# A change to a kernel

A Trainium2 kernel in Tile for eight cores. Each change is traced through the code before it is run; then its result is given, and at the end why.

## The inputs

From the reference program:

~~~python
D_MODEL = 1024
BATCH = 1
SEQ = 2048
DEPTH = 1
N_ATTN_HEADS = 4
ATTN_HEAD_DIM = 64
ATTN_V_DIM = 2 * ATTN_HEAD_DIM
ATTN_WIDTH = N_ATTN_HEADS * ATTN_V_DIM
LRU_WIDTH = D_MODEL - ATTN_WIDTH
LRU_BLOCKS = 8
LRU_BLOCK_DIM = LRU_WIDTH // LRU_BLOCKS
LRU_CONV_WIDTH = 4
LRU_CONV_LEFT = 2
LRU_C = 8.0
N_DIRECTIONS = 2
IN_WIDTH = 3 * ATTN_WIDTH + 2 * LRU_WIDTH
D_FF = 2816
FFN_CONV_WIDTH = 3
FFN_CONV_LEFT = (FFN_CONV_WIDTH - 1) // 2
Q_BLOCK = 128
NORM_EPS = 1e-6
kernel_name = "hymba_diffattn_rglru_convglu_encoder"
_drawn_inputs = setup_float32
def setup_float32(seed: int = 0) -> dict:
    key = jax.random.key(0)
    ks = jax.random.split(key, 24)
    f32 = jnp.float32
    def nrm(k, shape, scale):
        return jax.random.normal(k, shape, f32) * scale
    a0 = jax.random.uniform(ks[12], (DEPTH, N_DIRECTIONS, LRU_WIDTH), f32, 0.9, 0.999)
    s0 = a0 ** (1.0 / LRU_C)
    lru_lambda = jnp.log(s0) - jnp.log1p(-s0)
    return {
        "x": jax.random.normal(ks[0], (BATCH, SEQ, D_MODEL), f32),
        "attn_norm_g": 1.0 + nrm(ks[1], (DEPTH, D_MODEL), 0.02),
        "w_in": nrm(ks[2], (DEPTH, D_MODEL, IN_WIDTH), D_MODEL ** -0.5),
        "lambda_q1": nrm(ks[3], (DEPTH, ATTN_HEAD_DIM), 0.1),
        "lambda_k1": nrm(ks[4], (DEPTH, ATTN_HEAD_DIM), 0.1),
        "lambda_q2": nrm(ks[5], (DEPTH, ATTN_HEAD_DIM), 0.1),
        "lambda_k2": nrm(ks[6], (DEPTH, ATTN_HEAD_DIM), 0.1),
        "subln_g": 1.0 + nrm(ks[7], (DEPTH, ATTN_V_DIM), 0.02),
        "lru_conv_w": nrm(ks[8], (DEPTH, LRU_CONV_WIDTH, LRU_WIDTH), LRU_CONV_WIDTH ** -0.5),
        "lru_conv_b": nrm(ks[9], (DEPTH, LRU_WIDTH), 0.02),
        "lru_w_a": nrm(ks[10], (DEPTH, N_DIRECTIONS, LRU_BLOCKS, LRU_BLOCK_DIM, LRU_BLOCK_DIM), LRU_BLOCK_DIM ** -0.5),
        "lru_b_a": nrm(ks[11], (DEPTH, N_DIRECTIONS, LRU_WIDTH), 0.1),
        "lru_w_x": nrm(ks[13], (DEPTH, N_DIRECTIONS, LRU_BLOCKS, LRU_BLOCK_DIM, LRU_BLOCK_DIM), LRU_BLOCK_DIM ** -0.5),
        "lru_b_x": nrm(ks[14], (DEPTH, N_DIRECTIONS, LRU_WIDTH), 0.1),
        "lru_lambda": lru_lambda,
        "w_out": nrm(ks[15], (DEPTH, D_MODEL, D_MODEL), D_MODEL ** -0.5),
        "ffn_norm_g": 1.0 + nrm(ks[16], (DEPTH, D_MODEL), 0.02),
        "w_up": nrm(ks[17], (DEPTH, D_MODEL, 2 * D_FF), D_MODEL ** -0.5),
        "ffn_conv_w": nrm(ks[18], (DEPTH, FFN_CONV_WIDTH, 2 * D_FF), FFN_CONV_WIDTH ** -0.5),
        "ffn_conv_b": nrm(ks[19], (DEPTH, 2 * D_FF), 0.02),
        "w_down": nrm(ks[20], (DEPTH, D_FF, D_MODEL), D_FF ** -0.5),
        "final_norm_g": 1.0 + nrm(ks[21], (D_MODEL,), 0.02),
    }
def setup_float32(seed=0):
    import zlib
    import numpy as np
    out = dict(_drawn_inputs(seed))
    spreads = {}
    factors = {'lambda_q1': 3.932,
     'lambda_k1': 2.854,
     'lambda_q2': 8.0,
     'subln_g': 5.196,
     'lru_b_a': 5.804,
     'lru_b_x': 4.545,
     'ffn_norm_g': 4.282,
     'ffn_conv_b': 4.373,
     'final_norm_g': 2.746}
    for name, (base, spread) in spreads.items():
        noise = np.random.default_rng([zlib.crc32(name.encode()), seed]).standard_normal(out[name].shape)
        drawn = base * np.exp(spread * noise) if base else spread * noise
        out[name] = __import__('jax').numpy.asarray(drawn.astype(out[name].dtype))
    for name, factor in factors.items():
        out[name] = (out[name] * factor).astype(out[name].dtype)
    return out
def setup_inputs():
    return {k: jnp.asarray(v).astype(jnp.bfloat16) for k, v in setup_float32(0).items()}
~~~

## The kernel

This version passes the check below. Parts that the changes do not touch are left out, as marked.

~~~python
import numpy as np
import ml_dtypes
import concourse.bass as bass
import concourse.tile as tile
from concourse.kernels.custom_comms.operand import get_peer_info
from concourse.libnrt import ArmIdentity
from concourse import mybir
BF = mybir.dt.bfloat16
F32 = mybir.dt.float32
AF = mybir.ActivationFunctionType
ALU = mybir.AluOpType
AX = mybir.AxisListType
GROUPS = [list(range(8))]
EPS = 1e-6
D = 1024
S = 2048
DFF = 2816
KB = 1024
def input_shard_spec():
    ch = ("core_a", "core_b", "hbm")
    return {
        "x": (None, ch, None),
        "lru_conv_w": (None, None, ch),
        "lru_conv_b": (None, ch),
        "lru_w_a": (None, None, ch, None, None),
        "lru_b_a": (None, None, ch),
        "lru_w_x": (None, None, ch, None, None),
        "lru_b_x": (None, None, ch),
        "lru_lambda": (None, None, ch),
    }
# ... lines 31 to 34 left out
    one, zero = np.ones(S), np.zeros(S)
    aug = np.zeros((8, 3, 5, S), np.float32)
    corr = np.zeros((8, 128, 128), np.float32)
# ... lines 38 to 46 left out
        corr[r] = -2.0 * c * np.maximum(j - i, 0)
        sc[r] = [1.0 - r % 2, -(r % 2), 0.0 if r == 0 else 1.0, 0.0 if r == 7 else 1.0]
    return aug.astype(bf), corr.astype(bf), sc
def kernel(tc, ins, outs):
    nc = tc.nc
    with tc.tile_pool(name="sb", bufs=1) as sb, tc.tile_pool(
        name="ps", bufs=1, space=bass.MemoryType.PSUM
    ) as ps:
        ET = mybir.EngineType
        with tc.manual_schedule(engines={ET.PE, ET.Activation, ET.DVE, ET.Pool, ET.SP}):
            _body(tc, nc, ins, outs, sb, ps)
def _body(tc, nc, ins, outs, sb, ps):
    pe, act, dve, pool, sp = nc.tensor, nc.scalar, nc.vector, nc.gpsimd, nc.sync
    cnt = [0]
    def T(shape, dt, off, name):
        cnt[0] += 1
        n = f"{name}_{cnt[0]}"
        return sb.tile(shape, dt, offset=off, name=n, tag=n)
    def P(shape, bank, name, dt=F32):
        cnt[0] += 1
        n = f"{name}_{cnt[0]}"
        return ps.tile(shape, dt, offset=bank * 2048, name=n, tag=n)
    cur = [0]
    def C(shape, dt, name):
        size = int(np.prod(shape[1:])) * (2 if dt == BF else 4)
        size = (size + 31) // 32 * 32
        t = T(shape, dt, cur[0], name)
        cur[0] += size
        return t
# ... lines 76 to 81 left out
    rowmax_d = nc.dram_tensor("rowmax", [16, 128], BF)
    halo_d = nc.dram_tensor("halo_rows", [8, 2, D], BF)
    ident_t = C([128, 128], BF, "ident")
    corr_t = C([128, 128], BF, "corr")
    ident, corr = ident_t[:], corr_t[:]
    ident2t = C([128, 64], BF, "ident2t")
    eps = C([128, 2], F32, "eps")
# ... lines 89 to 93 left out
    gsub = C([128, 1], BF, "gsub")
    gsub32 = C([128, 1], F32, "gsub32")
    gfin = C([128, 512], BF, "gfin")
    cwr = C([44, 4, 128], BF, "cwr")
# ... lines 98 to 100 left out
    kk = C([128, 6], F32, "kk")
    wga = C([128, 2, 64], BF, "wga")
    wgx = C([128, 2, 64], BF, "wgx")
    dg = C([128, 2, 128], BF, "dg")
    lq = C([128, 4, 64], BF, "lq")
    lp = C([128, 2, 64], F32, "lp")
    ls = C([128, 4], F32, "ls")
    fac = C([128, 1], F32, "fac")
    ssq = C([128, 4], F32, "ssq")
    mhalf = C([128, 4], F32, "mhalf")
    half = C([128, 1], F32, "half")
    rs = C([128, 16], F32, "rs")
    rso = C([128, 8], F32, "rso")
    fss = C([128, 8], F32, "fss")
    ones2 = C([128, 2], BF, "ones2")
    nmx = C([128, 2], BF, "nmx")
    gd = C([1, 4], F32, "gd")
    flag = C([1, 1], mybir.dt.int32, "flag")
    mxb = C([128, 16], F32, "mxb")
    nmax = C([128, 16], BF, "nmax")
    nmaxT = C([16, 128], BF, "nmaxT")
    fin_ss = C([128, 8], F32, "fin_ss")
    hcol = C([128, 8, 2], BF, "hcol")
    O_WOUT = 9 * KB
    assert cur[0] <= O_WOUT, cur[0]
    O_WUP = O_WOUT + 16 * KB
    O_WDN = O_WUP + 88 * KB
    O_R = O_WDN + 44 * KB
    cur[0] = O_R
    rQ = C([128, 8, 512], BF, "rQ")
    QR = C([128, 8, 256], BF, "QR")
    V = C([128, 16, 129], BF, "V")
    O_PT = cur[0]
    cur[0] += 6 * KB
    oS = [C([128, 8, 128], BF, "oS") for _ in range(2)]
    O_CS = cur[0]
    cS = [C([128, 8, 128], BF, "cS") for _ in range(2)]
    yr = C([128, 4, 256], BF, "yr")
    O_YSD = cur[0]
# ... lines 140 to 144 left out
    O_TMP = cur[0]
# ... lines 146 to 158 left out
    act.dma_start(out=lpar[:, 7:8], in_=ins["lru_lambda"].rearrange("o d c -> (d c) o"))
    act.dma_start(out=ident, in_=id_d[:, :])
    for t in range(2):
        sp.dma_start(out=xm[:, t, :], in_=x[0, t * 128 : (t + 1) * 128, :])
    sp.dma_start(out=gatt[:], in_=ins["attn_norm_g"][0, :].rearrange("(k p) -> p k", p=128))
    def load_win(c0, n):
        sp.dma_start(
            out=win[:, :, c0 : c0 + n], in_=w_in[0, :, c0 : c0 + n].rearrange("(k p) c -> p k c", p=128)
        )
    for c0 in (1536, 1792, 2048, 2304):
        load_win(c0, 256)
    sp.dma_start(out=wga[0:64], in_=ins["lru_w_a"][0, :, 0].rearrange("d i j -> i d j"))
    sp.dma_start(out=wgx[64:128], in_=ins["lru_w_x"][0, :, 0].rearrange("d i j -> i d j"))
    for c0 in (0, 512):
        load_win(c0, 256)
    for i, nm in enumerate(("lambda_q1", "lambda_k1", "lambda_q2", "lambda_k2")):
        sp.dma_start(out=lq[:, i, :], in_=ins[nm][:, :].to_broadcast([128, 64]))
    for d in range(2):
        pool.dma_start(out=lpar[64 * d : 64 * d + 64, 0:4], in_=ins["lru_conv_w"][0].rearrange("t c -> c t"))
        pool.dma_start(out=lpar[64 * d : 64 * d + 64, 4:5], in_=ins["lru_conv_b"].rearrange("o c -> c o"))
    pool.dma_start(out=lpar[:, 5:6], in_=ins["lru_b_a"].rearrange("o d c -> (d c) o"))
    pool.dma_start(out=lpar[:, 6:7], in_=ins["lru_b_x"].rearrange("o d c -> (d c) o"))
    warm = T([128, 512], BF, O_TMP, "warm")
    dve.memset(warm[:], 0.0)
    dve.memset(eps[:, 0:1], EPS)
    dve.memset(mhalf[:], -0.5)
    dve.memset(half[:], 0.5)
    xr = T([128, S + 4], BF, O_WDN, "xr")
    dve.memset(xr[64:128, 0:1], 0.0)
    dve.memset(xr[64:128, S + 1 : S + 4], 0.0)
    dve.memset(rQ[64:128].bitcast(mybir.dt.uint32), 0)
    dve.memset(QR[64:128].bitcast(mybir.dt.uint32), 0)
    dve.memset(ones2[:], 0.0)
    dve.memset(ones2[0:64, 0:1], 1.0)
    dve.memset(ones2[64:128, 1:2], 1.0)
    def warmup(n, bank=7):
        pw = P([128, 512], bank, "pwarm")
        for _ in range(n):
            pe.matmul(pw[:], warm[:, 0:128], warm[:], start=True, stop=True)
    warmup(16)
    def rstd(ap, eps=EPS):
        if eps:
            pool.tensor_scalar(ap, ap, eps, None, ALU.add)
        pool.tensor_tensor(ap, ap, mhalf[:, 0 : ap.shape[1]], ALU.pow)
    act.activation(junk[:, 0, :], xm[:, 0, :], AF.Square, scale=D**-0.5, accum_out=ssq[:, 0:1])
    dve.tensor_tensor_reduce(
        junk[:, 1, :], xm[:, 1, :], xm[:, 1, :], 1.0 / D, EPS, ALU.mult, ALU.add, ssq[:, 1:2]
    )
    dve.tensor_copy(gatt32[:], gatt[:])
    rstd(ssq[:, 0:1])
    rstd(ssq[:, 1:2], 0.0)
    for t in range(2):
        dve.tensor_scalar(xs[:, t, :], xm[:, t, :], ssq[:, t : t + 1], None, ALU.mult)
    for t in range(2):
        tp = [P([128, 4, 128], 2 * t + e, "tp", BF) for e in range(2)]
        for e in range(2):
            for k in range(4):
                pe.transpose(tp[e][:, k, :], xs[:, t, (4 * e + k) * 128 : (4 * e + k + 1) * 128], ident)
        for k in range(4):
            for e in range(2):
                dst, g = hT[:, 4 * e + k, t * 128 : (t + 1) * 128], gatt32[:, 4 * e + k : 4 * e + k + 1]
                if e:
                    act.activation(dst, tp[e][:, k, :], AF.Copy, scale=g)
                else:
                    dve.tensor_scalar(dst, tp[e][:, k, :], g, None, ALU.mult)
    dve.tensor_copy(kk[:, 0:1], lpar[:, 7:8])
    act.activation(kk[:, 1:2], kk[:, 0:1], AF.Abs)
    act.activation(kk[:, 1:2], kk[:, 1:2], AF.Exp, scale=-1.0)
    act.activation(kk[:, 1:2], kk[:, 1:2], AF.Ln, bias=1.0)
    warmup(4)
    dve.memset(xr[0:64, 0:2], 0.0)
    dve.memset(xr[0:64, S + 2 : S + 4], 0.0)
    dve.memset(sV[:, :, :, 128:129], 1.0)
    dve.tensor_scalar(kk[:, 2:3], kk[:, 0:1], -1.0, 0.0, ALU.mult, ALU.max)
    dve.tensor_tensor(kk[:, 3:4], kk[:, 1:2], kk[:, 2:3], ALU.add)
    dve.tensor_scalar(kk[:, 4:5], kk[:, 3:4], -4.0, None, ALU.mult)
    dve.tensor_scalar(kk[:, 5:6], kk[:, 3:4], 4.0, None, ALU.mult)
    kneg, kpos = kk[:, 4:5], kk[:, 5:6]
    nbk = [0]
    def proj(c0, name):
        nbk[0] += 1
        pg = P([128, 256], 4 + nbk[0] % 4, name)
        for k in range(8):
            pe.matmul(pg[:], win[:, k, c0 : c0 + 128], hT[:, k, :], start=k == 0, stop=k == 7)
        return pg
    def proj_q(m):
        pg = proj(128 * m, "pq")
        for e in range(2):
            dve.tensor_copy(sQ[:, 2 * m + e, 0:256], pg[64 * e : 64 * e + 64, :])
    def proj_k(m):
        pg = proj(512 + 128 * m, "pk")
        for e in range(2):
            dst, src = sQ[:, 2 * m + e, 256:512], pg[64 * e : 64 * e + 64, :]
            if m == 3:
                dve.tensor_copy(dst, src)
            else:
                act.copy(dst, src)
    def proj_v(t, e, eng):
        pv = P([128, 2, 128], (0, 1, 6, 7)[2 * t + e], "pv")
        for k in range(8):
# ... lines 259 to 262 left out
        dst = sV[:, 4 * e : 4 * e + 4, t, 0:128].rearrange("p (i c) n -> p i c n", c=2)
        src = pv[:].rearrange("p i (o n) -> p i o n", o=1).to_broadcast([128, 2, 2, 128])
        if eng is act:
            act.copy(dst, src)
        else:
            dve.tensor_copy(dst, src)
    def alltoall(dst, src, pattern="R p S c -> S p R c", **kw):
        with tc.collective(replica_groups=GROUPS, shared_outs=[dst], sems=1) as cc:
            (recv,) = cc.sems
            cc.remote_dma_broadcast_einops(dst, src, remote_sem=recv, rearrange=pattern, **kw)
            cc.wait_inc(recv, 16, acquire=[dst])
    xcb = T([128, S], BF, O_WDN + 5 * KB, "xcb")
    th_i = T([128, S], BF, O_WDN + 17 * KB, "th_i")
# ... lines 276 to 279 left out
    def conv(c):
        px = P([128, 512], (0, 1, 7, 4)[c], "px")
        for t in range(2):
            o = c * 512 + 2 * t
            pe.matmul(px[:], dg[:, t, :], xr[:, o : o + 512], start=t == 0, stop=t == 1)
        dve.tensor_scalar(xcb[:, c * 512 : c * 512 + 512], px[:], lpar32[:, 4:5], None, ALU.add)
    def half(t, p):
        return t[:, p * 1024 : (p + 1) * 1024]
# ... lines 288 to 303 left out
    def gates_exp(p):
        act.activation(half(aa, p), prs[p], AF.Exp, bias=kneg, scale=kneg)
        act.activation(half(tau, p), prs[p], AF.Tanh, bias=kpos, scale=kpos)
    def gates_sq(p, eng):
        eng.tensor_tensor(half(uu, p), half(aa, p), half(aa, p), ALU.mult)
    def gates_x(p):
        dve.scalar_tensor_tensor(half(th_i, p), half(th_i, p), 1.0, half(xcb, p), ALU.add, ALU.mult)
    def gates_c2(p):
        dve.scalar_tensor_tensor(half(tau, p), half(uu, p), 1.0, half(tau, p), ALU.add, ALU.mult)
    def lru_sqrt():
        act.activation(tau[:], tau[:], AF.Sqrt, scale=0.25)
    def lru_u():
        for p in range(2):
            dve.tensor_tensor(half(uu, p), half(tau, p), half(th_i, p), ALU.mult)
# ... lines 318 to 322 left out
    for c0 in (256, 768):
# ... lines 324 to 346 left out
    for c0 in (1024, 1280):
# ... lines 348 to 387 left out
    dve.tensor_scalar(ls[:, 1:2], ls[:, 0:1], 0.2, None, ALU.add)
    dve.scalar_tensor_tensor(fac[:], ls[:, 1:2], sct[:, 1:2], sct[:, 0:1], ALU.mult, ALU.add)
    sp.dma_start(out=gffn[:], in_=ins["ffn_norm_g"][0, :].rearrange("(k p) -> p k", p=128))
    sp.dma_start(out=gsub[:], in_=ins["subln_g"].rearrange("o p -> p o"))
# ... lines 392 to 400 left out
    w_out = ins["w_out"]
    pool.tensor_copy(wout[0:1, 0, 0:1], V[0:1, 0, 0:1])
    for f in range(4):
        sp.dma_start(out=wout[:, f, :], in_=w_out[0, 128 * f : 128 * f + 128, :])
# ... lines 405 to 409 left out
    wup = [T([128, 2, 2 * DFF], BF, O_WUP + 22 * KB * q, "wup") for q in range(4)]
    wdn = [T([128, D], BF, O_WDN + 2 * KB * f, "wdn") for f in range(22)]
    def load_wup(i, after):
        k, h = i // 2, i % 2
        dst = wup[k // 2][:, k % 2, h * DFF : (h + 1) * DFF]
        pool.tensor_copy(dst[0:1, 0:1], after)
        sp.dma_start(out=dst, in_=ins["w_up"][0, k * 128 : k * 128 + 128, h * DFF : (h + 1) * DFF])
    def load_wdn(f, after):
        dst = wdn[f][:]
        pool.tensor_copy(dst[0:1, 0:1], after)
        sp.dma_start(out=dst, in_=ins["w_down"][0, f * 128 : f * 128 + 128, :])
    steps = [(par, hf, jp) for par in range(2) for hf in range(2) for jp in range(8)]
    pts, pos = {}, {}
    def scores(g, again=False, slot=None):
        par, hf, jp = steps[g]
        blocks = [par + 2 * (4 * hf + b) for b in range(4)]
        ts = slice(par * 128, par * 128 + 128)
        qv = [rQ[:, 4 * hf : 4 * hf + 4, ts], QR[:, 4 * hf : 4 * hf + 4, ts]]
        s = P([128, 2, 512], 4 * (1 - g % 2), "s")
        for jj in range(2):
            j = 2 * jp + jj
            kt = rQ[:, jp, 256 + jj * 128 : 384 + jj * 128]
            nr = sum(1 for b in blocks if b < j)
            dia = j in blocks
            if nr:
                pe.matmul(
                    s[:, jj, 0 : nr * 128], kt, qv[1][:, 0:nr, :], start=True, stop=True, skip_group_check=True
                )
            if nr < 4:
                pe.matmul(
                    s[:, jj, nr * 128 : 512], kt, qv[0][:, nr:4, :], start=True, stop=not dia,
                    skip_group_check=True,
                )
            if dia:
                pe.matmul(
                    s[:, jj, nr * 128 : nr * 128 + 128], ident, corr, start=False, stop=True,
                    skip_group_check=True,
                )
        pt = pts[g] if again else T([128, 2, 512], BF, O_PT + 2 * KB * (g % 3 if slot is None else slot), "pt")
        act.activation(pt[:], s[:], AF.Exp, scale=0.125)
        pts[g] = pt
    def pv(g):
        par, hf, jp = steps[g]
        if jp == 0 and g // 8 not in pos:
            pos[g // 8] = [P([128, 2, 129], 6 + b, "po") for b in range(2)]
        po = pos[g // 8]
        for b2 in range(2):
            for jj in range(2):
                j = 2 * jp + jj
                for e in range(2):
                    b = 2 * b2 + e
                    pe.matmul(
                        po[b2][:, e, :], pts[g][:, jj, b * 128 : (b + 1) * 128], V[:, j, :],
                        start=j == 0 and e == 0, stop=j == 15, skip_group_check=True,
                    )
        if jp == 7:
            g0 = (g // 8) * 4
            last = g == 31
            pc = T([128, 4, 129], F32, O_TMP, "pc")
            if not last:
                dve.tensor_copy(pc[:, 0:2, :], po[0][:])
                act.copy(pc[:, 2:4, :], po[1][:])
            for b in range(2):
                src = po[b] if last else pc[:, 2 * b : 2 * b + 2, :]
                r2 = rs[:, g0 + 2 * b : g0 + 2 * b + 2]
                dve.reciprocal(r2, src[:, :, 128:129])
                dve.tensor_scalar(r2, r2, fac[:, 0:1], None, ALU.mult)
                for e in range(2):
                    c = 2 * b + e
                    dve.tensor_scalar(
                        oS[par][:, 4 * hf + c, :], src[:, e, 0:128], rs[:, g0 + c : g0 + c + 1], None, ALU.mult
                    )
    WUP_STEPS = (0, 2, 3, 5, 6, 8, 9, 11, 17, 18, 20, 21, 23, 24, 26, 27)
    def attn(g0, g1, fill):
        for g in range(g0, g1):
            if g + 1 < 32:
                scores(g + 1)
            if g in WUP_STEPS:
                load_wup(WUP_STEPS.index(g), pts[g][0:1, 0, 0:1])
            pv(g)
            for fn in fill.get(g, ()):
                fn()
    def lru_scan(h):
        hs, order = slice(64 * h, 64 * h + 64), slice(None, None, -1 if h else 1)
        dve.tensor_tensor_scan(hh[hs, order], aa[hs, order], uu[hs, order], 0.0, ALU.mult, ALU.add)
    def lru_out(c):
        py = P([64, 2, 256], 2 + c % 2, "py")
        pe.matmul(py[:], ident2t[:], hh[:, c * 512 : (c + 1) * 512], start=True, stop=True)
        dve.tensor_tensor(
            ysd[:, 2 * c : 2 * c + 2, :], py[:], rG[:, 2 * c : 2 * c + 2, :], ALU.mult
        )
    def lru_send():
        alltoall(yr[:], ysd[:], "R (f p) S c -> S (R p) f c", sizes=dict(f=4))
    hfm = T([128, 8, 258], BF, O_YSD, "hfm")
    class Mix:
        def __init__(self, t):
            ob = O_WDN + 22 * KB + 7 * KB * t
            self.t = t
            self.od = T([128, 4, 128], BF, ob, "od")
            self.osq = T([128, 4, 128], BF, ob + KB, "osq")
            self.onT = T([128, 4, 128], BF, ob + 2 * KB, "onT")
            self.hs = T([128, D], BF, ob + 3 * KB, "hs")
            self.xq = T([128, D], BF, ob + 5 * KB, "xq")
        def a(self):
            t, od = self.t, self.od
            dve.tensor_tensor(od[:], cS[t][:, 0:8:2, :], cS[t][:, 1:8:2, :], ALU.add)
            self.ro = rso[:, 4 * t : 4 * t + 4]
            for h in range(4):
                if t == 0:
                    dve.tensor_tensor_reduce(
                        self.osq[:, h, :], od[:, h, :], od[:, h, :], 1.0 / 128, EPS, ALU.mult, ALU.add,
                        self.ro[:, h : h + 1],
                    )
                else:
                    act.activation(
                        self.osq[:, h, :], od[:, h, :], AF.Square, scale=128**-0.5, accum_out=self.ro[:, h : h + 1]
                    )
            rstd(self.ro, EPS * t)
        def b(self):
            od = self.od
            for h in range(4):
                dve.tensor_scalar(od[:, h, :], od[:, h, :], self.ro[:, h : h + 1], None, ALU.mult)
        def b2(self):
            od = self.od
            tq = P([128, 4, 128], 2, "tq", BF)
            for h in range(4):
                pe.transpose(tq[:, h, :], od[:, h, :], ident)
            if self.t == 0:
                dve.tensor_scalar(self.onT[:], tq[:], gsub32[:, 0:1], None, ALU.mult)
            else:
                act.activation(self.onT[:], tq[:], AF.Copy, scale=gsub32[:, 0:1])
        def c(self, i):
            t = self.t
            if i == 0:
                self.px2 = [P([128, 512], 2 + 4 * t + h, "px2") for h in range(2)]
            ts = slice(t * 128, (t + 1) * 128)
            h = i // 2
            for f in range(4 * (i % 2), 4 * (i % 2) + 4):
                lhs = yr[:, f, ts] if f < 4 else self.onT[:, f - 4, :]
                pe.matmul(
                    self.px2[h][:], lhs, wout[:, (f + 4) % 8, h * 512 : (h + 1) * 512], start=f == 0, stop=f == 7
                )
            if i % 2:
                hsl = slice(h * 512, (h + 1) * 512)
                dve.tensor_tensor(x2[:, t, hsl], self.px2[h][:], xm[:, t, hsl], ALU.add)
        def d(self):
            t = self.t
            self.ss = fss[:, t : t + 1]
            if t == 0:
                dve.tensor_tensor_reduce(
                    self.xq[:], x2[:, t, :], x2[:, t, :], 1.0 / D, EPS, ALU.mult, ALU.add, self.ss
                )
            else:
                act.activation(self.xq[:], x2[:, t, :], AF.Square, scale=D**-0.5, accum_out=self.ss)
            rstd(self.ss, EPS * t)
        def e(self):
            t, hs = self.t, self.hs
            if t == 0:
                dve.tensor_scalar(hs[:], x2[:, t, :], self.ss, None, ALU.mult)
            else:
                act.activation(hs[:], x2[:, t, :], AF.Copy, scale=self.ss)
        def f(self):
            tp = [P([128, 4, 128], 2 + e, "tpn", BF) for e in range(2)]
            for e in range(2):
                for k in range(4):
                    c = (4 * e + k) * 128
                    pe.transpose(tp[e][:, k, :], self.hs[:, c : c + 128], ident)
            for k in range(4):
                for e in range(2):
                    g, dst = gffn32[:, 4 * e + k : 4 * e + k + 1], hfm[:, 4 * e + k, 128 * self.t + 1 : 128 * self.t + 129]
                    if self.t and e:
                        act.activation(dst, tp[e][:, k, :], AF.Copy, scale=g)
                    else:
                        dve.tensor_scalar(dst, tp[e][:, k, :], g, None, ALU.mult)
    def ffn_params():
        pc = P([128, 4, 44], 3, "pc", BF)
        for i in range(4):
            pe.transpose(pc[:, i, :], cwr[:, i, :], ident[0:44, 0:44])
        dve.tensor_copy(cw32[:], pc[:])
        dve.tensor_copy(gffn32[:], gffn[:])
        dve.tensor_scalar(gsub32[:], gsub[:], 0.8, None, ALU.mult)
    def norms():
        pn = P([128, 16, 2], 2, "pn")
        for i in range(16):
            blk = sq[:, i // 4, (i % 4) * 128 : (i % 4) * 128 + 128]
            pe.matmul(pn[:, i, :], blk, ones2[:], start=True, stop=True, skip_group_check=True)
        pv4 = pn[:].rearrange("p (R s t) h -> p s R t h", s=2, t=2)
        for i in range(2):
            dve.tensor_reduce(nmx[:, i : i + 1], pv4[:, i], AX.XYZ, ALU.max)
    def bound():
        pm = P([1, 2, 128], 3, "pm")
        for i in range(2):
            pe.matmul(pm[:, i, :], nmx[:, i : i + 1], ident, start=True, stop=True, skip_group_check=True)
        dve.tensor_reduce(gd[:, 0:2], pm[:], AX.X, ALU.max)
        dve.tensor_tensor(gd[:, 2:3], gd[:, 0:1], gd[:, 1:2], ALU.mult)
        dve.tensor_scalar(flag[:], gd[:, 2:3], (60.0 * 8.0) ** 2, None, ALU.is_gt)
    def guard(g1):
        unsafe = nc.values_load(flag[:], min_val=0, max_val=1)
        with tc.If(unsafe > 0):
            for B in range(16):
                R, ts = B // 2, slice((B % 2) * 128, (B % 2) * 128 + 128)
                pr = P([128, 4, 512], 0, "prow")
                for b in range(4):
                    n = min(max(B + 1 - 4 * b, 0), 4)
                    for q, j0, j1 in ((rQ, 4 * b, 4 * b + n), (QR, 4 * b + n, 4 * b + 4)):
                        if j1 > j0:
                            spans = []
                            while j0 < j1:
                                e = j0 + 1 if j0 % 2 or j1 - j0 == 1 else j1 - (j1 - j0) % 2
                                spans.append((j0, e))
                                j0 = e
                            for k0, k1 in spans:
                                kt = (
                                    rQ[:, k0 // 2 : k1 // 2, 256:512]
                                    if k1 - k0 > 1
                                    else rQ[:, k0 // 2, 256 + (k0 % 2) * 128 : 384 + (k0 % 2) * 128]
                                )
                                dia = k0 <= B < k1
                                pe.matmul(
                                    pr[:, b, (k0 - 4 * b) * 128 : (k1 - 4 * b) * 128], q[:, R, ts], kt,
                                    start=True, stop=not dia, skip_group_check=True,
                                )
                                if dia:
                                    o = (B - 4 * b) * 128
                                    pe.matmul(
                                        pr[:, b, o : o + 128], corr, ident, start=False, stop=True,
                                        skip_group_check=True,
                                    )
                dve.tensor_reduce(mxb[:, B : B + 1], pr[:], AX.XY, ALU.max)
            dve.tensor_scalar(nmax[:], mxb[:], -1.0, None, ALU.mult)
            pT = P([16, 128], 0, "pT", BF)
            pe.transpose(pT[:], nmax[:], ident)
            dve.tensor_copy(nmaxT[:], pT[:])
            pool.dma_start(out=rowmax_d[:, :], in_=nmaxT[:])
            for row in (rQ[68:69, :, 0:256], QR[68:69, :, :]):
                pool.dma_start(out=row, in_=rowmax_d[:, :].rearrange("(o R a) q -> o R (a q)", o=1, a=2))
            for g in range(g1):
                scores(g, slot=(g1 + 1 + g % 2) % 3)
                pv(g)
            scores(g1, again=True)
    scores(0)
    fill = {0: [norms], 1: [bound], 2: [lambda: guard(3), lambda: gates_x(1), lru_u, lambda: lru_scan(0)], 8: [lambda: lru_scan(1)], 12: [lambda: lru_out(0), lambda: lru_out(1)], 13: [lambda: lru_out(2), lambda: lru_out(3)],
            14: [lru_send], 15: [ffn_params]}
    attn(0, 16, fill)
    alltoall(cS[0][:], oS[0][:])
    m0, m1 = Mix(0), Mix(1)
    attn(16, 32, {18: [m0.a], 19: [m0.b], 20: [m0.b2], 22: [lambda: m0.c(0)], 23: [lambda: m0.c(1)], 24: [lambda: m0.c(2)],
                  25: [lambda: m0.c(3)], 26: [m0.d], 28: [m0.e], 29: [m0.f]})
    alltoall(cS[1][:], oS[1][:])
    act.activation(fss[:, 6:7], eps[:, 0:1], AF.Gelu_apprx_tanh)
    NE = 18
    gt = T([128, 22, 256], BF, O_R, "gt")
    hf2 = T([128, 8, 134], BF, O_R + 43 * KB // 2, "hf2")
    nfb = [0]
    def up(f0, f1, src, dsts, fill):
        n = src.shape[2]
        m = n - 2
        wide = n > 256
        prev = None
        def finish(f, ac, gl):
            act.activation(gl[:, 0:m], ac[:, 0, 0:m], AF.Gelu_apprx_tanh)
            for (a, b), o in dsts:
                pool.tensor_tensor(gt[:, f, o : o + b - a], gl[:, a:b], ac[:, 1, a:b], ALU.mult)
        for f in range(f0, f1):
            nfb[0] += 1
            i = nfb[0] % 4
            if wide:
                pu = [P([128, n], (0, 4, 6, 2)[i] + h, "pu") for h in range(2)]
            else:
                pb = P([128, 2, n], (0, 1, 4, 5)[i], "pu")
                pu = [pb[:, h, :] for h in range(2)]
            ac = T([128, 2, 256], F32, O_R + 11 * KB + 2560 * i, "ac")
            gl = T([128, 256], BF, O_R + 13 * KB + 2560 * i, "gl")
            fis = (f, f + 22)
            for half, fi in enumerate(fis):
                for k in range(8):
                    pe.matmul(
                        pu[half][:, 0:n], wup[k // 2][:, k % 2, fi * 128 : (fi + 1) * 128], src[:, k, :],
                        start=k == 0, stop=k == 7,
                    )
            for half, fi in enumerate(fis):
                act.activation(
                    ac[:, half, 0:m], pu[half][:, 1 : m + 1], AF.Identity,
                    bias=cw32[:, 3, fi : fi + 1], scale=cw32[:, 1, fi : fi + 1],
                )
            for tap in (0, 2):
                for half, fi in enumerate(fis):
                    dve.scalar_tensor_tensor(
                        ac[:, half, 0:m], pu[half][:, tap : tap + m], cw32[:, tap, fi : fi + 1], ac[:, half, 0:m],
                        ALU.mult, ALU.add,
                    )
            if prev:
                finish(*prev)
            prev = (f, ac, gl)
            for fn in fill.get(f, ()):
                fn()
        finish(*prev)
    def halo():
        with tc.collective(replica_groups=GROUPS, shared_outs=[halo_d[:, :, :]], sems=2) as cc:
            for i, src in enumerate((m0.hs[0:1, :], m1.hs[127:128, :])):
                cc.remote_dma_broadcast_einops(
                    halo_d[:, i, :], src, remote_sem=cc.sems[i], repeat="R p c -> S (R p) c"
                )
                cc.wait_inc(cc.sems[i], 16, acquire=[halo_d[:, i, :]])
        with nc.allow_non_contiguous_dma(reason="halo"):
            for i, off in ((0, 7), (1, 1)):
                sp.dma_start(
                    out=hcol[:, :, i],
                    in_=halo_d[bass.ds((pid + off) % 8, 1), 1 - i, :].rearrange("o (k p) -> p (o k)", p=128),
                )
    def halo_in():
        for i, col in ((0, 0), (1, 257)):
            dve.scalar_tensor_tensor(
                hfm[:, :, col], hcol[:, :, i], sct[:, 2 + i : 3 + i], gffn32[:], ALU.mult, ALU.mult
            )
    def wd(f0, f1):
        def run():
            for f in range(f0, f1):
                load_wdn(f, hfm[0:1, 0, 257:258] if f >= 11 else cS[1][0:1, 0, 0:1])
        return run
    up(0, NE, hfm[:, :, 1:129], [((0, 126), 1)],
       {1: [m1.a, lambda: m1.c(0)], 2: [lambda: m1.c(2)], 3: [m1.b], 5: [wd(0, 3)], 6: [m1.b2, wd(3, 6)],
        8: [lambda: m1.c(1), lambda: m1.c(3)], 9: [m1.d, wd(6, 11)], 10: [m1.e, halo], 12: [m1.f], 14: [halo_in]})
    pool.tensor_copy(hf2[:, :, 0:3], hfm[:, :, 0:3])
    pool.tensor_copy(hf2[:, :, 3:134], hfm[:, :, 127:258])
    up(NE, 22, hfm, [((0, 256), 0)], {NE: [wd(11, 22)]})
    up(0, NE, hf2, [((3, 132), 127), ((0, 1), 0)], {})
    by_logical = {}
    for k in range(128):
        a = ArmIdentity(k, n=128)
        by_logical[a.logical] = a.pa
    def route(logical):
        info = get_peer_info(by_logical[logical], by_logical[logical - logical % 8])
        return info.peer_pid, info.peer_routing_id, info.peer_dma_mask
    TILES = ((1, 0), (1, 1), (0, 0), (0, 1))
    ev = [T([128, 8, 512], BF, O_WUP + (24 + 8 * i) * KB, "ev") for i in range(4)]
    x2s = [T([128, 512], F32, O_R + (24 + 2 * i) * KB, "x2s") for i in range(4)]
    for i, (t, q) in enumerate(TILES):
        for h in range(2):
            sp.dma_start(
                out=x2s[i][64 * h : 64 * h + 64, :], in_=x2[64 * q : 64 * q + 64, t, 512 * h : 512 * h + 512]
            )
    pair = T([128, 2, 64], F32, O_TMP, "pair")
    for h in range(2):
        dve.tensor_copy(pair[:, h, :], ident2t[:])
    with tc.collective(replica_groups=GROUPS, shared_outs=[e[:] for e in ev], sems=8) as cc:
        cc.wait_entry_barrier(synchronizes=[])
        def finish(i):
            t, q = TILES[i]
            last = i == 3
            xg, fin, fs = parts[i]
            pss = P([128, 1], (0, 4, 1, 5)[i], "pss")
            pe.matmul(pss[:], pair[:].rearrange("p h m -> p (h m)"), fs[:, 0:1], start=True, stop=True)
            dve.tensor_scalar(fs[:, 1:2], pss[:], EPS, None, ALU.add)
            rstd(fs[:, 1:2], 0.0)
            dve.tensor_scalar(fin[:], xg[:], fs[:, 1:2], None, ALU.mult)
            rows = outs[0][0].rearrange("(r t q p) (h n) -> t q h p r n", r=8, t=2, q=2, h=2)[t][q]
            queues = (sp, act) if last else (sp, sp)
            engines = [mybir.EngineType.Pool, mybir.EngineType.SP] + [mybir.EngineType.Activation] * last
            for arm in tc.SwitchCoreId(engines, n=128):
                r = arm.logical % 8
# ... lines 771 to 808 left out
~~~

## The check

Each version is built for the chip and then run in the instruction-level simulator with its race detector on. The run must end, and the outputs must be finite and agree with the reference within bounds. A version can fail by a data race, a semaphore race, a deadlock, NaN or inf, wrong values, a read of memory that it has not written, or a refusal by the build. The simulator fills memory that was never written with NaN and refuses most reads of bytes that still belong to an earlier tile. Tile gives a tile its slot at its first write; tiles of one tag take their slots in the order in which the code first writes them, while other ready work may be reordered; a deadlock over slots is found when the kernel is built.

## Change 1, to the kernel above

~~~diff
--- before.py
+++ after.py
@@ -113,10 +113,12 @@
     rso = C([128, 8], F32, "rso")
     fss = C([128, 8], F32, "fss")
     ones2 = C([128, 2], BF, "ones2")
+    ones = C([128, 128], BF, "ones")
     nmx = C([128, 2], BF, "nmx")
     gd = C([1, 4], F32, "gd")
     flag = C([1, 1], mybir.dt.int32, "flag")
-    mxb = C([128, 16], F32, "mxb")
+    mxb = C([128, 16, 2], F32, "mxb")
+    mxr = C([128, 16], F32, "mxr")
     nmax = C([128, 16], BF, "nmax")
     nmaxT = C([16, 128], BF, "nmaxT")
     fin_ss = C([128, 8], F32, "fin_ss")
@@ -188,6 +190,7 @@
     dve.memset(xr[64:128, S + 1 : S + 4], 0.0)
     dve.memset(rQ[64:128].bitcast(mybir.dt.uint32), 0)
     dve.memset(QR[64:128].bitcast(mybir.dt.uint32), 0)
+    dve.memset(ones[:], 1.0)
     dve.memset(ones2[:], 0.0)
     dve.memset(ones2[0:64, 0:1], 1.0)
     dve.memset(ones2[64:128, 1:2], 1.0)
@@ -445,47 +448,61 @@
                     s[:, jj, nr * 128 : nr * 128 + 128], ident, corr, start=False, stop=True,
                     skip_group_check=True,
                 )
-        pt = pts[g] if again else T([128, 2, 512], BF, O_PT + 2 * KB * (g % 3 if slot is None else slot), "pt")
+        if not again:
+            i = g % 4 if slot is None else slot
+            pts[g] = T([128, 2, 512], BF, O_PT + 2 * KB * i if i < 3 else O_WDN + 38 * KB, "pt")
+        pt = pts[g]
         act.activation(pt[:], s[:], AF.Exp, scale=0.125)
-        pts[g] = pt
+    acc = T([128, 1024], F32, O_WDN + 40 * KB, "acc")
+    accb = T([128, 1024], BF, O_CS + 2 * KB, "accb")
+    sums = {}
     def pv(g):
         par, hf, jp = steps[g]
-        if jp == 0 and g // 8 not in pos:
-            pos[g // 8] = [P([128, 2, 129], 6 + b, "po") for b in range(2)]
-        po = pos[g // 8]
-        for b2 in range(2):
+        q = g // 8
+        if q not in pos:
+            pos[q] = P([128, 512], 6 + q % 2, "po")
+            if q == 0:
+                sums[q] = P([128, 512], 3, "psum")
+        for jj in range(2):
+            pe.matmul(
+                pos[q][:], V[:, 2 * jp + jj, 0:128], pts[g][:, jj, :], start=jp == 0 and jj == 0,
+                stop=jp == 7 and jj == 1, skip_group_check=True,
+            )
+        if q == 0:
             for jj in range(2):
-                j = 2 * jp + jj
-                for e in range(2):
-                    b = 2 * b2 + e
-                    pe.matmul(
-                        po[b2][:, e, :], pts[g][:, jj, b * 128 : (b + 1) * 128], V[:, j, :],
-                        start=j == 0 and e == 0, stop=j == 15, skip_group_check=True,
-                    )
-        if jp == 7:
-            g0 = (g // 8) * 4
-            last = g == 31
-            pc = T([128, 4, 129], F32, O_TMP, "pc")
-            if not last:
-                dve.tensor_copy(pc[:, 0:2, :], po[0][:])
-                act.copy(pc[:, 2:4, :], po[1][:])
-            for b in range(2):
-                src = po[b] if last else pc[:, 2 * b : 2 * b + 2, :]
-                r2 = rs[:, g0 + 2 * b : g0 + 2 * b + 2]
-                dve.reciprocal(r2, src[:, :, 128:129])
-                dve.tensor_scalar(r2, r2, fac[:, 0:1], None, ALU.mult)
-                for e in range(2):
-                    c = 2 * b + e
-                    dve.tensor_scalar(
-                        oS[par][:, 4 * hf + c, :], src[:, e, 0:128], rs[:, g0 + c : g0 + c + 1], None, ALU.mult
-                    )
+                pe.matmul(
+                    sums[q][:], ones[:], pts[g][:, jj, :], start=jp == 0 and jj == 0, stop=jp == 7 and jj == 1,
+                    skip_group_check=True,
+                )
+        elif jp:
+            a = pts[g - 1][:].rearrange("p j n -> p (j n)") if jp == 1 else acc[:]
+            b = pts[g][:].rearrange("p j n -> p (j n)")
+            o = accb[:] if jp == 7 else acc[:]
+            for eng, c0, c1 in ((dve, 0, SPLIT), (pool, SPLIT, 1024)):
+                eng.tensor_tensor(o[:, c0:c1], a[:, c0:c1], b[:, c0:c1], ALU.add)
+    SPLIT = 640
+    def norm(q):
+        par, hf = q // 2, q % 2
+        if q:
+            sums[q] = P([128, 512], 6 if q == 3 else 3, "psum")
+            for jj in range(2):
+                pe.matmul(
+                    sums[q][:], ones[:], accb[:, jj * 512 : jj * 512 + 512], start=jj == 0, stop=jj == 1,
+                    skip_group_check=True,
+                )
+        rc = T([128, 512], F32, O_TMP, "rc")
+        dve.reciprocal(rc[:], sums[q][:])
+        dst = oS[par][:, 4 * hf : 4 * hf + 4, :].rearrange("p c n -> p (c n)")
+        dve.scalar_tensor_tensor(dst, rc[:], fac[:, 0:1], pos[q][:], ALU.mult, ALU.mult)
     WUP_STEPS = (0, 2, 3, 5, 6, 8, 9, 11, 17, 18, 20, 21, 23, 24, 26, 27)
-    def attn(g0, g1, fill):
+    def attn(g0, g1, pre, fill):
         for g in range(g0, g1):
             if g + 1 < 32:
                 scores(g + 1)
             if g in WUP_STEPS:
                 load_wup(WUP_STEPS.index(g), pts[g][0:1, 0, 0:1])
+            for fn in pre.get(g, ()):
+                fn()
             pv(g)
             for fn in fill.get(g, ()):
                 fn()
@@ -513,31 +530,27 @@
         def a(self):
             t, od = self.t, self.od
             dve.tensor_tensor(od[:], cS[t][:, 0:8:2, :], cS[t][:, 1:8:2, :], ALU.add)
-            self.ro = rso[:, 4 * t : 4 * t + 4]
+            if t == 0:
+                dve.tensor_tensor(self.osq[:], od[:], od[:], ALU.mult)
+            else:
+                act.activation(self.osq[:], od[:], AF.Square)
+        def a2(self):
+            self.ro = rso[:, 4 * self.t : 4 * self.t + 4]
+            pq = P([128, 4], 3, "pq4")
             for h in range(4):
-                if t == 0:
-                    dve.tensor_tensor_reduce(
-                        self.osq[:, h, :], od[:, h, :], od[:, h, :], 1.0 / 128, EPS, ALU.mult, ALU.add,
-                        self.ro[:, h : h + 1],
-                    )
-                else:
-                    act.activation(
-                        self.osq[:, h, :], od[:, h, :], AF.Square, scale=128**-0.5, accum_out=self.ro[:, h : h + 1]
-                    )
-            rstd(self.ro, EPS * t)
+                pe.matmul(
+                    pq[:, h : h + 1], self.osq[:, h, :], ones[:, 0:1], start=True, stop=True, skip_group_check=True
+                )
+            dve.tensor_scalar(self.ro, pq[:], 1.0 / 128, EPS, ALU.mult, ALU.add)
+            rstd(self.ro, 0.0)
         def b(self):
-            od = self.od
             for h in range(4):
-                dve.tensor_scalar(od[:, h, :], od[:, h, :], self.ro[:, h : h + 1], None, ALU.mult)
+                dve.tensor_scalar(self.osq[:, h, :], ident, self.ro[:, h : h + 1], None, ALU.mult)
         def b2(self):
-            od = self.od
-            tq = P([128, 4, 128], 2, "tq", BF)
+            tq = P([128, 4, 128], 3, "tq")
             for h in range(4):
-                pe.transpose(tq[:, h, :], od[:, h, :], ident)
-            if self.t == 0:
-                dve.tensor_scalar(self.onT[:], tq[:], gsub32[:, 0:1], None, ALU.mult)
-            else:
-                act.activation(self.onT[:], tq[:], AF.Copy, scale=gsub32[:, 0:1])
+                pe.matmul(tq[:, h, :], ones[:], self.osq[:, h, :], start=True, stop=True, skip_group_check=True)
+            dve.scalar_tensor_tensor(self.onT[:], self.od[:], gsub32[:, 0:1], tq[:], ALU.mult, ALU.mult)
         def c(self, i):
             t = self.t
             if i == 0:
@@ -597,7 +610,7 @@
         for i in range(2):
             dve.tensor_reduce(nmx[:, i : i + 1], pv4[:, i], AX.XYZ, ALU.max)
     def bound():
-        pm = P([1, 2, 128], 3, "pm")
+        pm = P([1, 2, 128], 2, "pm")
         for i in range(2):
             pe.matmul(pm[:, i, :], nmx[:, i : i + 1], ident, start=True, stop=True, skip_group_check=True)
         dve.tensor_reduce(gd[:, 0:2], pm[:], AX.X, ALU.max)
@@ -608,7 +621,8 @@
         with tc.If(unsafe > 0):
             for B in range(16):
                 R, ts = B // 2, slice((B % 2) * 128, (B % 2) * 128 + 128)
-                pr = P([128, 4, 512], 0, "prow")
+                prs2 = [P([128, 2, 512], 4 * h, "prow") for h in range(2)]
+                pr = [prs2[b // 2][:, b % 2, :] for b in range(4)]
                 for b in range(4):
                     n = min(max(B + 1 - 4 * b, 0), 4)
                     for q, j0, j1 in ((rQ, 4 * b, 4 * b + n), (QR, 4 * b + n, 4 * b + 4)):
@@ -626,17 +640,19 @@
                                 )
                                 dia = k0 <= B < k1
                                 pe.matmul(
-                                    pr[:, b, (k0 - 4 * b) * 128 : (k1 - 4 * b) * 128], q[:, R, ts], kt,
+                                    pr[b][:, (k0 - 4 * b) * 128 : (k1 - 4 * b) * 128], q[:, R, ts], kt,
                                     start=True, stop=not dia, skip_group_check=True,
                                 )
                                 if dia:
                                     o = (B - 4 * b) * 128
                                     pe.matmul(
-                                        pr[:, b, o : o + 128], corr, ident, start=False, stop=True,
+                                        pr[b][:, o : o + 128], corr, ident, start=False, stop=True,
                                         skip_group_check=True,
                                     )
-                dve.tensor_reduce(mxb[:, B : B + 1], pr[:], AX.XY, ALU.max)
-            dve.tensor_scalar(nmax[:], mxb[:], -1.0, None, ALU.mult)
+                for h in range(2):
+                    dve.tensor_reduce(mxb[:, B, h : h + 1], prs2[h][:], AX.XY, ALU.max)
+            dve.tensor_reduce(mxr[:], mxb[:], AX.X, ALU.max)
+            dve.tensor_scalar(nmax[:], mxr[:], -1.0, None, ALU.mult)
             pT = P([16, 128], 0, "pT", BF)
             pe.transpose(pT[:], nmax[:], ident)
             dve.tensor_copy(nmaxT[:], pT[:])
@@ -644,17 +660,19 @@
             for row in (rQ[68:69, :, 0:256], QR[68:69, :, :]):
                 pool.dma_start(out=row, in_=rowmax_d[:, :].rearrange("(o R a) q -> o R (a q)", o=1, a=2))
             for g in range(g1):
-                scores(g, slot=(g1 + 1 + g % 2) % 3)
+                scores(g, slot=(g1 + 1 + g % 2) % 4)
                 pv(g)
             scores(g1, again=True)
     scores(0)
-    fill = {0: [norms], 1: [bound], 2: [lambda: guard(3), lambda: gates_x(1), lru_u, lambda: lru_scan(0)], 8: [lambda: lru_scan(1)], 12: [lambda: lru_out(0), lambda: lru_out(1)], 13: [lambda: lru_out(2), lambda: lru_out(3)],
-            14: [lru_send], 15: [ffn_params]}
-    attn(0, 16, fill)
-    alltoall(cS[0][:], oS[0][:])
     m0, m1 = Mix(0), Mix(1)
-    attn(16, 32, {18: [m0.a], 19: [m0.b], 20: [m0.b2], 22: [lambda: m0.c(0)], 23: [lambda: m0.c(1)], 24: [lambda: m0.c(2)],
-                  25: [lambda: m0.c(3)], 26: [m0.d], 28: [m0.e], 29: [m0.f]})
+    pre = {8: [lambda: norm(0)], 16: [lambda: norm(1), lambda: alltoall(cS[0][:], oS[0][:])], 24: [lambda: norm(2)],
+           30: [m0.f]}
+    fill = {0: [norms, lambda: gates_x(1)], 1: [bound], 2: [lambda: guard(3), lru_u, lambda: lru_scan(0), lambda: lru_scan(1)],
+            10: [lambda: lru_out(0), lambda: lru_out(1)], 11: [lambda: lru_out(2), lambda: lru_out(3)], 12: [lru_send],
+            13: [ffn_params], 20: [m0.a], 21: [m0.a2], 22: [m0.b, lambda: m0.c(0)], 23: [m0.b2],
+            24: [lambda: m0.c(1)], 25: [lambda: m0.c(2)], 26: [lambda: m0.c(3)], 27: [m0.d], 28: [m0.e]}
+    attn(0, 32, pre, fill)
+    norm(3)
     alltoall(cS[1][:], oS[1][:])
     act.activation(fss[:, 6:7], eps[:, 0:1], AF.Gelu_apprx_tanh)
     NE = 18
@@ -728,7 +746,7 @@
                 load_wdn(f, hfm[0:1, 0, 257:258] if f >= 11 else cS[1][0:1, 0, 0:1])
         return run
     up(0, NE, hfm[:, :, 1:129], [((0, 126), 1)],
-       {1: [m1.a, lambda: m1.c(0)], 2: [lambda: m1.c(2)], 3: [m1.b], 5: [wd(0, 3)], 6: [m1.b2, wd(3, 6)],
+       {1: [lambda: m1.c(0)], 2: [lambda: m1.c(2)], 3: [m1.a], 4: [m1.a2], 5: [m1.b, wd(0, 3)], 6: [m1.b2, wd(3, 6)],
         8: [lambda: m1.c(1), lambda: m1.c(3)], 9: [m1.d, wd(6, 11)], 10: [m1.e, halo], 12: [m1.f], 14: [halo_in]})
     pool.tensor_copy(hf2[:, :, 0:3], hfm[:, :, 0:3])
     pool.tensor_copy(hf2[:, :, 3:134], hfm[:, :, 127:258])
~~~

### Trace

1. Inventory, in diff order.
 - Constants: `ones` [128,128] BF is added, `mxb` becomes [128,16,2], and `mxr` [128,16] F32 is added; `ones` is memset.
 - `scores`: the pt ring goes from three slots to four, the fourth at `O_WDN + 38 * KB`.
 - `acc` (F32, 4 KB at `O_WDN + 40 * KB`) and `accb` (BF, 2 KB at `O_CS + 2 * KB`) are new.
 - `pv`: output is transposed into one bank, 6 + q%2; row sums go to bank 3 for q=0, otherwise through DVE and Pool adds.
 - `norm` is new: banks 3 and 6, `rc` at `O_TMP`. `attn` gains `pre`.
 - `Mix.a/a2/b/b2`: work on transposed data, bank 3. `bound`: bank 3 becomes 2. `guard`: `prow` sits in banks 0-1 and 4-5, slots modulo 4.
 - Fill tables are reordered; `up` runs m1 stages at other steps.

2. Constant space. Is `assert cur[0] <= O_WOUT` still true? `ones` adds 256 bytes, `mxb` goes from 64 to 128, `mxr` adds 64: 384 in all. The printed `C` calls before the assert come to 5696 bytes, padded to 32. Eight lines are left out. The small tiles used but not printed are `sct`, `gatt`, `gatt32`, `gffn`, `gffn32`, `lpar`, `lpar32` and `cw32` (704 bytes), which would bring it to roughly 6.7 KB before growth against 9216. The exact total cannot be formed, but nothing points to less than 384 bytes of room.

3. pt ring. `i = g % 4 if slot is None else slot`. Steps 0 to 3 take slots 0, 1, 2, 3; step 4 takes slot 0. At trip g, `scores(g + 1)` is written before `pv(g)`, so slot (g+1)%4 last held g-3, whose readers `pv(g-3)`, (at jp=1) `pv(g-2)` and, at the `WUP_STEPS`, the copy in `load_wup` are earlier in program order. At g=9, `pts[g - 1]` is step 8 in slot 0, next rewritten by `scores(12)`, written in trip 11. Slot 3 spans 38-40 KB of the w_down area, which is `wdn[19]`, loaded only by `wd(11, 22)` at `NE`, well after step 31. Are gate tiles still alive there at `scores(3)`? `xr`, `xcb` and `th_i` reach 21 KB and Mix tiles 22-36 KB; the offsets of `aa`, `tau`, `uu` and `hh` are in the omitted lines. That stays open and carries no verdict.

4. PV arithmetic. `pe.matmul(pos[q][:], V[:, 2 * jp + jj, 0:128], pts[g][:, jj, :], ...)`: K=128 keys, M=128 value columns, N=512, so one full bank. The start flag is set at j=0, the stop flag at j=15. The former ones column of V is simply unread. For q=0, `ones` as stationary puts the same key sum on every partition. Both groups own separate banks, 6 and 3, so neither start clears the other's written-bits; the Trainium skill's PSUM page says a starting matmul clears them across the bank in the quadrants it writes.

5. Sums for q>0. At g=8 (jp=0) no add runs. At g=9, `acc` = pt8 + pt9. At g=10 to 14 it adds in place. At g=15, `o = accb[:]`. Columns 0:640 belong to DVE and 640:1024 to Pool, each reading only its own columns. In `norm`, the second matmul reads 512:1024, crossing both parts, so Tile must wait for both writers; the accesses are ordinary tracked ones. Operands are SBUF only, so Pool is legal. `SPLIT` is assigned before the first call of `pv`. Rounding eight terms once to bf16 at the end is small. The hazard closes.

6. Bank calendar. s: even g in 4-5, odd g in 0-1.
 - Bank 3: q=0 sums until `norm(0)` before pv(8); py at 10 and 11; `pc` at 13; `norm(1)` at 16; `pq4` at 21; `tq` at 23; `norm(2)` before pv(24); `px2[1]` first written by `m0.c(2)` at 25, completed at 26; `tpn` at 30. Although `px2[1]` is created at 22, its slot is taken only at first write.
 - Bank 2: pn, pm, py, then `px2[0]` open from 22 to 24 with no other user between.
 - Banks 6 and 7: q=2 reuses 6 at g=16 after `norm(0)`; q=3 reuses 7 at g=24 after `norm(1)`; `norm(3)` puts its sums in 6 after `norm(2)` has read `pos[2]`. m1's px2 takes 6 and 7 after `norm(3)`.
 Nothing overlaps.

7. `norm`. `rc` is 2048 bytes, smaller than the former `pc` of 2064 there. `dve.scalar_tensor_tensor(dst, rc[:], fac[:, 0:1], pos[q][:], ...)` has one PSUM tensor input, which the skill's PSUM page permits for VectorE. Is a per-partition `fac` right now that partitions are value columns? `lq` is broadcast to 128 partitions, so the lambda is uniform; `sct` is filled out of sight but the old code likewise needed one value for all queries. The removed division by `rs` has its replacement here.

8. Exchange layout. `"R p S c -> S p R c"` leaves p and c alone, so `cS` now holds [value, R, query]. `od` adds head pairs. `a2` contracts values: lhsT `osq[:, h, :]`, rhs `ones[:, 0:1]`, giving [query,1] per head. `1.0 / 128, EPS` with `rstd(self.ro, 0.0)` matches the old mean for both t. `b` makes diag(rstd); `b2` with `ones` spreads rstd[query] over all partitions; `onT` = od * gsub * tq, indexed [value, head, query], the very layout the old transpose produced. `b` overwrites `osq` after `a2` has read it: same tile, so tracked.

9. `accb` against `cS[1]`. They cover the same bytes, and peers write `cS[1]` remotely. Could a peer land early? `norm(3)` is the last reader of `accb`, and `alltoall(cS[1][:], oS[1][:])` follows it with `shared_outs=[dst]`, so the destination is declared to the collective, whose entry step covers it. The only place that narrows this is `cc.wait_entry_barrier(synchronizes=[])` in the last collective, not here.

10. `guard(3)`. Live at entry: pts[3] in slot 3. `(g1 + 1 + g % 2) % 4` gives 0, 1, 0, so slot 3 is spared and `scores(3, again=True)` rewrites it through the same tile. `pv(0)` restarts both open banks 6 and 3; `prow` in 0-1 and 4-5 avoids them, while the old banks 0-3 would have hit the sums. `mxb[:, B, h : h + 1]` takes an XY maximum; `mxr` reduces the last axis to [128,16]. Shapes fit.

11. Order of stages. `gates_x(1)` at 0 precedes `lru_u` at 2; both scans at 2 precede `lru_out` at 10; `lru_send` at 12 precedes `m0.c(0)` at 22; `ffn_params` at 13 supplies `gsub32` before 23. `m0.c(1)` at 24 follows `b2` at 23; `d` 27, `e` 28, `f` 30. For m1: a 3, a2 4, b 5, b2 6, c(1) 8. Does Pool stall a cycle at 16? The exchange there needs `norm(1)`, which needs only adds from step 15 and PE work already reached, so Pool's adds from 17 onwards are not in its path.

12. Weighing. No fault follows from the printed lines. The riskiest new access is the remote write onto `accb`, closed by the `shared_outs=[dst]` collective placed after `norm(3)`; next is slot 3 and `acc` over unseen gate tiles. The forecast is that it passes.

Verdict before the run: it passes the check (chance of passing: 77 in 100).

### Result

The version passed the check.

## Why change 1 passed

A near version deadlocked:

~~~text
concourse.bass_interp.DeadlockException: Deadlock detected!
Tile prow_156_750 (needed by I-751, InstMatmult from kernel.py::640) is waiting for a slot of tag 'prow_156' (without tag= or offset=, a tile's tag is its name) of pool 'ps' (bufs=1); live tiles on the bytes of that tag's free slots: psum_149_679.
If tiles on the same bytes must be live at the same time, give one of them other bytes, for example with offset= or a larger ring window.
Core 0, ins I-752, InstMatmult from kernel.py::646 deadlocked waiting for instruction I-751, InstMatmult from kernel.py::640 to start in instruction I-752
[cut]
~~~

From that version to this one:

~~~diff
--- before.py
+++ after.py
@@ -118,5 +118,6 @@
     gd = C([1, 4], F32, "gd")
     flag = C([1, 1], mybir.dt.int32, "flag")
-    mxb = C([128, 16], F32, "mxb")
+    mxb = C([128, 16, 2], F32, "mxb")
+    mxr = C([128, 16], F32, "mxr")
     nmax = C([128, 16], BF, "nmax")
     nmaxT = C([16, 128], BF, "nmaxT")
@@ -621,5 +622,6 @@
             for B in range(16):
                 R, ts = B // 2, slice((B % 2) * 128, (B % 2) * 128 + 128)
-                pr = P([128, 4, 512], 0, "prow")
+                prs2 = [P([128, 2, 512], 4 * h, "prow") for h in range(2)]
+                pr = [prs2[b // 2][:, b % 2, :] for b in range(4)]
                 for b in range(4):
                     n = min(max(B + 1 - 4 * b, 0), 4)
@@ -639,5 +641,5 @@
                                 dia = k0 <= B < k1
                                 pe.matmul(
-                                    pr[:, b, (k0 - 4 * b) * 128 : (k1 - 4 * b) * 128], q[:, R, ts], kt,
+                                    pr[b][:, (k0 - 4 * b) * 128 : (k1 - 4 * b) * 128], q[:, R, ts], kt,
                                     start=True, stop=not dia, skip_group_check=True,
                                 )
@@ -645,9 +647,11 @@
                                     o = (B - 4 * b) * 128
                                     pe.matmul(
-                                        pr[:, b, o : o + 128], corr, ident, start=False, stop=True,
+                                        pr[b][:, o : o + 128], corr, ident, start=False, stop=True,
                                         skip_group_check=True,
                                     )
-                dve.tensor_reduce(mxb[:, B : B + 1], pr[:], AX.XY, ALU.max)
-            dve.tensor_scalar(nmax[:], mxb[:], -1.0, None, ALU.mult)
+                for h in range(2):
+                    dve.tensor_reduce(mxb[:, B, h : h + 1], prs2[h][:], AX.XY, ALU.max)
+            dve.tensor_reduce(mxr[:], mxb[:], AX.X, ALU.max)
+            dve.tensor_scalar(nmax[:], mxr[:], -1.0, None, ALU.mult)
             pT = P([16, 128], 0, "pT", BF)
             pe.transpose(pT[:], nmax[:], ident)
~~~

The easiest place to break is `guard(3)`, which runs after `pv(2)`, inside the accumulation groups of q=0. At that point `sums[0] = P([128, 512], 3, "psum")` and `pos[0]` in bank 6 are open: `norm(0)`, which reads them, is written only before `pv(8)`.

The near version took `pr = P([128, 4, 512], 0, "prow")`. That is 8192 bytes per partition, banks 0 to 3, so it covered the bank of `psum`. The row-maximum matmul needed bytes that `psum` would release only after work written behind the guard. The message names exactly this pair: `prow_156_750` waits and the live tile is `psum_149_679`.

Here `P([128, 2, 512], 4 * h, "prow")` takes banks 0-1 and 4-5. Those are the banks of the score tiles `s`, whose last reader is an exponential written before the guard, so they can be released. Bank 2 is also avoided, and bank 3 is left to the sums.

The deciding rule comes from the message: tiles on the same bytes cannot be live together. The split of the maximum follows from it: two reductions fill `mxb[:, B, h : h + 1]` and `mxr` joins them.

On a chip. No chip run of this version is shown, and a pass in the simulator leaves that open.

The trace in hindsight. The forecast was right. Step 10 decided it: it placed `prow` in 0-1 and 4-5 and stated that "the old banks 0-3 would have hit the sums", which is the near version's failure; step 6 had the bank 3 calendar that supports it.

Recounted: growth 256 + 64 + 64 = 384 bytes, guard slots 0, 1, 0, `rc` 2048 against 2064 bytes for the former `pc`.

Step 3 left the gate tiles' offsets open and step 2 the constant total, both because of left-out lines; the pass settles both for the build and the simulator. Step 9 leaned on the collective's entry step, which the printed lines do not show; the pass reported no race there in the simulator.

To carry over. When a change keeps a new PSUM accumulator open across a rarely taken branch, list the banks of every tile inside that branch and compare them with the tiles whose last reader is written after it.
